# A change to a kernel

A Trainium2 kernel in Tile. Each change is traced through the code before it is run; then its result is given, and at the end why.

## The inputs

From the reference program:

~~~python
D_MODEL = 1024
BATCH = 1
SEQ = 1024
DEPTH = 2
DEC_BATCH = 8
DEC_SEQ = 4
PAST_LEN = 8192
PAGE_SIZE = 128
N_EVEN = (DEPTH + 1) // 2
N_ODD = DEPTH // 2
A_WIDTH = D_MODEL // 2
A_GROUP = 16
A_GROUPS = A_WIDTH // A_GROUP
A_STATE = 64
S5_MIN_STEP = 1e-3
S5_MAX_STEP = 1e-1
B_WIDTH = D_MODEL // 2
B_EXPAND = 128
B_HEADS = B_WIDTH // B_EXPAND
B_KDIM = B_EXPAND
B_VDIM = B_WIDTH // B_HEADS
B_CHUNK = 16
EVEN_SPLITS = tuple(int(s) for s in np.cumsum([A_WIDTH, A_WIDTH, B_WIDTH, B_WIDTH, B_WIDTH]))
EVEN_IN = 2 * A_WIDTH + 4 * B_WIDTH
C_HEAD = 64
C_HEADS = D_MODEL // C_HEAD
C_DECAY_LORA = max(32, int(round(1.8 * D_MODEL ** 0.5 / 32)) * 32)
C_AAA_LORA = max(32, int(round(1.8 * D_MODEL ** 0.5 / 32)) * 32)
C_MV_LORA = max(32, int(round(1.3 * D_MODEL ** 0.5 / 32)) * 32)
C_GATE_LORA = max(32, int(round(0.6 * D_MODEL ** 0.8 / 32)) * 32)
C_VRES_LAYERS = max(N_ODD - 1, 0)
DECAY_SCALE = math.exp(-0.5)
RMS_EPS = 1e-6
GN_EPS = 64e-5
~~~

The reference program's inputs, by name, type and shape:

~~~text
x_prompt: float32 [1, 1024, 1024]
x_sample: float32 [8, 4, 1024]
state_ssm_re: float32 [1, 8, 32, 64]
state_ssm_im: float32 [1, 8, 32, 64]
state_hgrn: float32 [1, 8, 4, 128, 128]
state_wkv: float32 [1, 8, 16, 64, 64]
state_shift: float32 [1, 8, 1024]
norm_w: float32 [2, 1024]
final_norm_w: float32 [1024]
even_w_in: float32 [1, 1024, 3072]
even_w_out: float32 [1, 1024, 1024]
ssm_lambda_re: float32 [1, 32, 64]
ssm_lambda_im: float32 [1, 32, 64]
ssm_log_step: float32 [1, 32]
ssm_b_re: float32 [1, 32, 64, 16]
ssm_b_im: float32 [1, 32, 64, 16]
ssm_c_re: float32 [1, 32, 16, 64]
ssm_c_im: float32 [1, 32, 16, 64]
ssm_d: float32 [1, 32, 16]
ssm_glu_w: float32 [1, 512, 512]
ssm_glu_b: float32 [1, 512]
hgrn_lower_bounds: float32 [1, 512]
hgrn_norm_w: float32 [1, 128]
rw_mix: float32 [1, 6, 1024]
rw_w_rkvz: float32 [1, 4, 1024, 1024]
rw_w0: float32 [1, 1024]
rw_w1: float32 [1, 1024, 64]
rw_w2: float32 [1, 64, 1024]
rw_a0: float32 [1, 1024]
rw_a1: float32 [1, 1024, 64]
rw_a2: float32 [1, 64, 1024]
rw_v0: float32 [0, 1024]
rw_v1: float32 [0, 1024, 32]
rw_v2: float32 [0, 32, 1024]
rw_g1: float32 [1, 1024, 160]
rw_g2: float32 [1, 160, 1024]
rw_k_k: float32 [1, 1024]
rw_k_a: float32 [1, 1024]
rw_r_k: float32 [1, 16, 64]
rw_ln_w: float32 [1, 1024]
rw_ln_b: float32 [1, 1024]
rw_w_o: float32 [1, 1024, 1024]
~~~

## The kernel

This version passes the check below. Parts that the changes do not touch are left out, as marked.

~~~python
import math
from contextlib import ExitStack, contextmanager
import concourse.bass as bass
import concourse.tile as tile
from concourse import mybir
from concourse.masks import make_identity
F32 = mybir.dt.float32
F32R = mybir.dt.float32r
U32 = mybir.dt.uint32
I32 = mybir.dt.int32
AF = mybir.ActivationFunctionType
ALU = mybir.AluOpType
# ... lines 13 to 17 left out
KT = D // 128
CH = 352
NCH = 3
UN = 2
# ... lines 22 to 27 left out
class Builder:
    def __init__(self, tc, I, O, dbg=None):
# ... lines 30 to 33 left out
        self.stagger, self.lead, self.rate, self.rate1 = 4, 4, 1.25, 2.0
# ... lines 35 to 52 left out
    def split(self, hi, lo, x, lo_pool=False):
        self.nc.scalar.activation(hi, x, AF.Copy)
        e = self.nc.gpsimd if lo_pool else self.nc.vector
        e.tensor_tensor(out=lo, in0=x, in1=hi.bitcast(F32), op=ALU.subtract)
    def weights(self, src, nk, m=128, name="w", q=None):
# ... lines 58 to 62 left out
        self.split(wh, wl, ws)
        return wh, wl
    def dense(self, w, xh, xl, out, m=128):
        wh, wl = w
        nk = len(xh)
        for c in range(NCH):
            c0 = c * CH
            ps = self.pp.tile([128, CH], F32, tag="d", name="dps", bufs=2)
            for k in range(nk):
                a, b = xh[k][:, c0:c0 + CH], xl[k][:, c0:c0 + CH]
# ... lines 73 to 75 left out
            with self.tc.high_priority():
# ... lines 77 to 103 left out
    def load_x(self, xp):
# ... lines 105 to 123 left out
        xh, xl = [], []
        for k in range(KT):
# ... lines 126 to 130 left out
            a = self.xx.tile([128, NT], F32R, tag="xh", name="xh", bufs=8)
            b = self.xx.tile([128, NT], F32R, tag="xl", name="xl", bufs=8)
            self.split(a, b, xn)
            xh.append(a)
            xl.append(b)
        return xh, xl
    def proj_in(self, xh, xl, order):
        nc = self.nc
        W = self.I["even_w_in"][0]
        for m in order:
# ... lines 141 to 149 left out
            self.dense(w, xh, xl, out)
# ... lines 151 to 165 left out
    def s5_params(self, keep, sp):
# ... lines 167 to 244 left out
        while k < 8:
# ... lines 246 to 282 left out
        for tr, ti, n in ((jr, ji, 16), (ir, ii, 8)):
# ... lines 284 to 288 left out
            while 2 * k < n:
# ... lines 290 to 308 left out
        for t, (x, y) in ((self.h0, ("re", "im")), (self.h0s, ("im", "re"))):
            for q in range(2):
                st = sp.tile([128, 128], F32, tag="st", name="st", bufs=2)
                for c, nm in ((0, x), (64, y)):
                    self.dma(st[:, c:c + 64], I[f"state_ssm_{nm}"][0, 4 * q:4 * q + 4].rearrange("b g p -> (b g) p"))
                ps = self.pp.tile([128, 128], F32, tag="x", name="hps", bufs=6)
                nc.tensor.transpose(ps, st, self.ident)
# ... lines 316 to 423 left out
    def s5_finish(self, sp):
# ... lines 425 to 427 left out
        ft = sp.tile([128, 128], F32, tag="st", name="st", bufs=2)
# ... lines 429 to 431 left out
        for q in range(2):
            ps = self.pp.tile([128, 128], F32, tag="x", name="fps", bufs=6)
            nc.tensor.transpose(ps, self.sfin[:, 4 * q:4 * q + 4, :].rearrange("p b g -> p (b g)"), self.ident)
            ft = sp.tile([128, 128], F32, tag="st", name="st", bufs=2)
# ... lines 436 to 601 left out
    def split_tiles(self, tiles):
        xh, xl = [], []
        for k, x in enumerate(tiles):
            a = self.xx.tile([128, NT], F32R, tag="xh", name="xh", bufs=8)
            b = self.xx.tile([128, NT], F32R, tag="xl", name="xl", bufs=8)
            self.split(a, b, x, lo_pool=k % 2 == 1)
            xh.append(a)
            xl.append(b)
        return xh, xl
# ... lines 611 to 631 left out
    def proj_out(self, sp, W, src, res, out_d, name):
# ... lines 633 to 638 left out
        xh, xl = self.split_tiles(cat)
        for m in range(KT):
# ... lines 641 to 643 left out
            self.dense(w, xh, xl, lambda ps, c0, n: V.tensor_tensor(
# ... lines 645 to 647 left out
    def l1_pools(self, st):
        P = lambda name, **kw: st.enter_context(self.tc.tile_pool(name=name, bufs=1, **kw))
        self.pp, self.wp, self.xx, self.ev = P("l1ps", space=PSUM), P("l1w"), P("l1x"), P("l1e")
        self.prep, self.ch = P("pre"), P("chn")
    def PS(self, *sh):
        return self.pp.tile([128, *sh], F32, tag="m", name="m", bufs=2)
    def weights2(self, src, nk, m=128, name="w"):
        with self.tc.high_priority():
            wh = self.wp.tile([128, nk, m], F32R, tag="wh", name=f"{name}h", bufs=2)
            wl = self.wp.tile([128, nk, m], F32R, tag="wl", name=f"{name}l", bufs=2)
            for k in range(0, nk, 4):
                ws = self.wp.tile([128, 4, m], F32, tag="ws", name=f"{name}s", bufs=2)
                if isinstance(src, tuple):
                    for i, x in enumerate(src):
# ... lines 662 to 664 left out
                self.split(wh[:, k:k + 4], wl[:, k:k + 4], ws)
        return wh, wl
    def stage(self, tag, *sh, dt=F32):
        return self.prep.tile([128, *sh], dt, tag=tag, name=tag, bufs=2 if tag in ("ek", "es", "ea", "er") else 1)
    def bank(self):
        return self.pp.tile([128, 512], F32, tag="d", name="dps", bufs=4)
    def dense2(self, w, xs, cuts, out, m=128):
        wh, wl = w
        ps = [self.bank() for _ in cuts]
        for k, (a, b) in enumerate(xs):
            for p, (c0, n) in zip(ps, cuts):
                for i, (u, v) in enumerate(((wh, a), (wh, b), (wl, a))):
                    self.nc.tensor.matmul(p[:m, :n], u[:, k, :], v[:, c0:c0 + n], start=k == 0 and i == 0,
                                          stop=k == len(xs) - 1 and i == 2)
        with self.tc.high_priority():
            for p, (c0, n) in zip(ps, cuts):
                out(p[:m, :n], c0, n)
    def norm1(self, hf):
# ... lines 683 to 703 left out
        for p0, q in cuts:
            ps = self.bank()
            nc.tensor.matmul(ps[:, :q], self.ones, acc[:, p0:p0 + q], start=True, stop=True)
            A.activation(rs[:, p0:p0 + q], ps[:, :q], AF.Sqrt, bias=self.eps, scale=1.0 / D)
        V.reciprocal(out=rs[:, :n], in_=rs[:, :n])
        for k, x in enumerate(self.xn):
# ... lines 710 to 717 left out
                G.tensor_copy(x[:, 0:1], self.edge[:, k:k + 1])
                G.tensor_copy(self.last[:, k, 0:1], x[:, 512:513])
                G.tensor_copy(self.last[:, k, 1:9].unsqueeze(2), smp[:, :, NS:NS + 1])
            else:
                G.memset(x[:, 0:1], 0.0)
                G.tensor_copy(self.edge[:, k:k + 1], x[:, 512:513])
            if "xn1" in self.dbg:
                self.nc.sync.dma_start(self.dbg["xn1"][k, :, c0:c0 + 512], x[:, 1:513])
        if hf:
            lo = self.stage("BK", KT, 128)
            for q in range(2):
                ps = self.PS(4, 128)
                for j in range(4):
                    nc.tensor.transpose(ps[:9, j], self.last[:, 4 * q + j], self.ident)
                self.evac(lo[:9, 4 * q:4 * q + 4], ps[:9], 512)
            lf = lo[:].rearrange("p k f -> p (k f)")
            self.dma(self.O["p_shift"][0], lf[0:1])
            self.dma(self.O["s_shift"][0], lf[1:9])
    def l1_constants(self, kp):
        nc, V = self.nc, self.nc.vector
        K = lambda name, *sh: kp.tile([128, *sh], F32, name=name)
        self.edge, self.last, self.sh = K("edge", KT), K("last", KT, 9), K("sh", KT, NB)
        self.omix = K("omix", 6 * KT)
        V.tensor_scalar(out=self.omix, in0=self.mix, scalar1=-1.0, scalar2=1.0, op0=ALU.mult, op1=ALU.add)
        sl = self.stage("BK", KT, 128)
        self.dma(sl[:8].rearrange("p k f -> p (k f)"), self.I["state_shift"][0])
        ps = self.PS(KT, NB)
        for k in range(KT):
            nc.tensor.transpose(ps[:, k], sl[:8, k], self.ident[:8, :8])
        self.evac(self.sh, ps, KT * NB)
        self.rs1 = K("rs1", 544)
        V.memset(self.rs1, 1.0)
        V.memset(self.rs1[:, 0:512].rearrange("p (n c) -> p n c", c=64)[:, :, 0:1], 0.0)
        V.memset(self.rs1[:, 512:544].rearrange("p (b t) -> p b t", t=NS)[:, :, 0:1], 0.0)
        self.SA = [K(f"SA{p}", 64) for p in range(KT)]
    def pair(self, n):
        return [self.xx.tile([128, 544], F32R, tag=t, name=t, bufs=self.nxh) for t in ("xh", "xl")]
    def cut(self, t, n, m=128):
        h, l = self.pair(n)
        self.split(h[:m, :n], l[:m, :n], t[:m, :n])
        return h, l
    def mixed(self, hf, m):
        V, A = self.nc.vector, self.nc.scalar
        c0, n, cuts = HALF[hf]
        xs = []
        with self.tc.high_priority():
            for k, x in enumerate(self.xn):
                j = m * KT + k
                c, o = self.mix[:, j:j + 1], self.omix[:, j:j + 1]
                xh, xl = self.pair(n)
                for p0 in (0, 256):
                    t, y = (self.ev.tile([128, 288], F32, tag=g, name=g, bufs=2) for g in ("mt", "mx"))
                    A.activation(t[:, 0:256], x[:, 1 + p0:257 + p0], AF.Copy, scale=o)
                    V.scalar_tensor_tensor(out=y[:, 0:256], in0=x[:, p0:p0 + 256], scalar=c, in1=t[:, 0:256],
                                           op0=ALU.mult, op1=ALU.add)
                    q = 256
                    if hf and p0:
                        smp = x[:, 513:553].rearrange("p (b t) -> p b t", t=NS + 1)
                        s3 = lambda t: t[:, 256:288].rearrange("p (b t) -> p b t", t=NS)
# ... lines 777 to 783 stand in the diff
        src = self.I["rw_g2"][0, :, 128 * t:128 * t + 128]
        T = lambda tag, dt: self.wp.tile([128, 2, 128], dt, tag=tag, name=tag, bufs=2)
        with self.tc.high_priority():
            ws, wh, wl = T("w2s", F32), T("w2h", F32R), T("w2l", F32R)
            self.dma2(ws[:, 0], src[0:128])
            self.dma2(ws[0:32, 1], src[128:160])
            self.split(wh[:, 0], wl[:, 0], ws[:, 0])
            self.split(wh[0:32, 1], wl[0:32, 1], ws[0:32, 1])
            self.evac(wh[32:64, 1], ws[0:32, 1], 128)
            self.evac(wh[64:96, 1], wl[0:32, 1].bitcast(F32), 128)
        return wh, wl
    def product(self, ps, w, x, c0, n, first, last):
        (wh, wl), (xh, xl) = w, x
        cs = slice(c0, c0 + n)
        self.nc.tensor.matmul(ps, wh, xh[:, cs], start=first, stop=False)
        self.nc.tensor.matmul(ps, wh, xl[:, cs], start=False, stop=False)
        self.nc.tensor.matmul(ps, wl, xh[:, cs], start=False, stop=last)
    def evt(self, name="ev"):
        return self.ev.tile([128, 544], F32, tag="ev", name=name, bufs=3)
    def l1_first(self, hf):
        nc, I, V, A = self.nc, self.I, self.nc.vector, self.nc.scalar
        c0, n, cuts = HALF[hf]
        cs = slice(c0, c0 + n)
        lo = self.evt("lora")
        for nm, m, r0 in (("w", 1, 0), ("a", 4, 64)):
            xs = self.mixed(hf, m)
            w = self.weights2(I[f"rw_{nm}1"][0], KT, m=64)
            self.dense2(w, xs, cuts, (lambda ps, q0, q: A.activation(lo[0:64, q0:q0 + q], ps, AF.Tanh)) if nm == "w" else
                        (lambda ps, q0, q: A.activation(lo[64:128, q0:q0 + q], ps, AF.Copy)), m=64)
            yield
        wa = self.cut(lo, n)
        wh, wl = self.weights2((I["rw_w2"][0], I["rw_a2"][0]), KT)
        for m in range(KT):
            for r0, bias, dst, name in ((0, self.w0, self.sw_d, "sw"), (64, self.a0, self.a_d, "aa")):
                rs, ev = slice(r0, r0 + 64), self.evt()
                for q0, q in cuts:
                    ps = self.bank()[:, :q]
                    self.product(ps, (wh[rs, m], wl[rs, m]), (wa[0][rs], wa[1][rs]), q0, q, True, True)
                    A.activation(ev[:, q0:q0 + q], ps, AF.Sigmoid, bias=bias[:, m:m + 1])
                self.dma2(dst[m][:, cs], ev[:, :n])
                self.dump(name, ev, (m, slice(0, 128), cs))
            yield
        for j, m, dst, name in ((0, 0, self.r_d, "r"), (1, 2, self.k_d, "k"), (2, 3, self.v_d, "v")):
            xs = self.mixed(hf, m)
            for t in range(KT):
                w = self.weights2(I["rw_w_rkvz"][0, j, :, 128 * t:128 * t + 128], KT)
                ev = self.evt()
                self.dense2(w, xs, cuts, lambda ps, q0, q: self.evac(ev[:, q0:q0 + q], ps, q))
                self.dma2(dst[t][:, cs], ev[:, :n])
                if name in self.dbg:
                    self.dma(self.dbg[name][t][:, cs], ev[:, :n])
                if name == "k":
# ... lines 836 to 841 stand in the diff
        c0, n, cuts = HALF[hf]
        xs = self.mixed(hf, 5)
        gs = []
        for r0, m in ((0, 128), (128, 32)):
            w = self.weights2(I["rw_g1"][0, :, r0:r0 + m], KT, m=m)
            t = self.evt("gl")[:, :n]
# ... lines 848 to 854 stand in the diff
                A.activation(g[0:32], t[0:32], AF.Copy)
                V.tensor_tensor(out=g[32:64], in0=t[0:32], in1=g[0:32].bitcast(F32), op=ALU.subtract)
                A.activation(g[64:96], t[0:32], AF.Copy)
            yield
        for t in range(KT):
            ms = slice(128 * t, 128 * t + 128)
            w = self.weights2(I["rw_w_rkvz"][0, 3, :, ms], KT)
            ev = self.evt()
            self.dense2(w, xs, cuts, lambda ps, q0, q: A.activation(ev[:, q0:q0 + q], ps, AF.Silu))
            wh, wl = self.second(t)
            for q0, q in cuts:
                ps = self.bank()[:, :q]
                self.product(ps, (wh[:, 0], wl[:, 0]), gs[0], q0, q, True, False)
# ... lines 868 to 873 stand in the diff
        K = lambda name, *sh, dt=F32: kp.tile([128, *sh], dt, name=name)
        vec = {}
        for nm in ("k_k", "k_a", "ln_w", "ln_b"):
            t = K(nm, KT)
            self.dma(t, I[f"rw_{nm}"][0].rearrange("(k p) -> p k", p=128))
            vec[nm] = t
        t = K("r_k", KT)
        self.dma(t, I["rw_r_k"][0].rearrange("(k h) n -> (h n) k", h=2))
        vec["r_k"] = t
        self.omka = K("omka", KT)
        V.tensor_scalar(out=self.omka, in0=vec["k_a"], scalar1=-1.0, scalar2=1.0, op0=ALU.mult, op1=ALU.add)
        self.rwv = vec
        self.blk, self.blkm = K("blk", 128), K("blkm", 128)
        for t, x in ((self.blk, 1.0), (self.blkm, 1.0 / 64)):
            V.memset(t, 0.0)
            V.memset(t[0:64, 0:64], x)
            V.memset(t[64:128, 64:128], x)
        self.cm = K("cm", 2, 64)
        for r in (0, 64):
            for j in range(2):
                G.affine_select(out=self.cm[r:r + 64, j], in_=self.ones[r:r + 64, 0:64], pattern=[[1, 64]],
                                compare_op=ALU.is_ge, fill=0.0, base=j - 1, channel_multiplier=-1)
        self.bm2 = K("bm2", NB)
        self.cms = K("cms", 2, 32)
        for r in (0, 32, 64, 96):
            o = self.bm2[r:r + 32]
            G.affine_select(out=o, in_=self.ones[r:r + 32, :NB], pattern=[[-NS, NB]], compare_op=ALU.is_ge, fill=0.0,
                            base=0, channel_multiplier=1)
            G.affine_select(out=o, in_=o, pattern=[[NS, NB]], compare_op=ALU.is_ge, fill=0.0, base=NS - 1, channel_multiplier=-1)
            for j in range(2):
                o = self.cms[r:r + 32, j]
                G.affine_select(out=o, in_=self.ones[r:r + 32, 0:32], pattern=[[1, 32]],
                                compare_op=ALU.is_ge, fill=0.0, base=j - 1, channel_multiplier=-1)
                V.tensor_tensor(out=o.rearrange("p (b t) -> p b t", t=NS), in0=o.rearrange("p (b t) -> p b t", t=NS),
                                in1=self.bm2[r:r + 32].unsqueeze(2).broadcast_to([32, NB, NS]), op=ALU.mult)
        self.gneps, self.lnb = K("gneps", 1), K("lnb", 1)
        V.memset(self.gneps, GN_EPS)
        V.memset(self.lnb, 16.0 * math.log(2.0))
        self.SM = [K(f"SM{i}", 5, 32) for i in range(KT)]
        self.PC = [K(f"PC{i}", 24) for i in range(KT)]
    def rwkv_pre(self, hf, p):
        nc = self.nc
        V, G, A = nc.vector, nc.gpsimd, nc.scalar
        T = lambda name, *sh, bufs=1: self.prep.tile([128, *sh], F32, tag=name, name=name, bufs=bufs)
        c1 = lambda t: t[:, p:p + 1]
        W = self.rwv
        SM, PC = self.SM[p], self.PC[p]
        c0, n, cuts = HALF[hf]
        gs = slice(c0, c0 + n)
        k, sw, a, r = (T(x, 544, bufs=2)[:, :n] for x in ("ek", "es", "ea", "er"))
        for t, d in ((k, self.k_d), (sw, self.sw_d), (a, self.a_d), (r, self.r_d)):
            self.dma(t, d[p][:, gs])
        ZR, BK = T("ZR", 8, 2, 64), T("BK", 8, 2, 64)
        t1, t2, t3, t4 = (T(f"e{i}", 544)[:, :n] for i in range(4))
        A.activation(t1, k, AF.Copy, scale=c1(W["k_k"]))
        A.activation(t2, t1, AF.Square)
        for q0, q in cuts:
            cs = slice(q0, q0 + q)
            ps = self.PS(q)
            nc.tensor.matmul(ps, self.blk, t2[:, cs], start=True, stop=True)
            V.tensor_scalar(out=t2[:, cs], in0=ps, scalar1=1e-24, scalar2=None, op0=ALU.max)
        A.activation(t2, t2, AF.Ln, scale=4294967296.0)
        A.activation(t2, t2, AF.Exp, scale=-0.5, bias=self.lnb)
        V.tensor_tensor(out=t1, in0=t1, in1=t2, op=ALU.mult)
        pr = lambda t: t[:, 0:512].rearrange("p (n c) -> p n c", c=64)
        V.tensor_tensor_scan(out=t3, data0=self.rs1[:, :n], data1=sw, initial=0.0, op0=ALU.mult, op1=ALU.add)
        V.tensor_tensor(out=t4, in0=t3, in1=sw, op=ALU.subtract)
        P = sw
        A.activation(P, t3, AF.Exp, scale=-CDEC)
        A.activation(t3, t3, AF.Exp, scale=CDEC)
        A.activation(t4, t4, AF.Exp, scale=-CDEC)
        A.activation(PC[:, 8 * hf:8 * hf + 8].unsqueeze(2), pr(P)[:, :, 63:64], AF.Copy)
        if hf:
            A.activation(PC[:, 16:24].unsqueeze(2), P[:, 512:544].rearrange("p (b t) -> p b t", t=NS)[:, :, NS - 1:NS], AF.Copy)
        def both(e, x, y, main, j):
            e.tensor_tensor(out=main, in0=pr(x), in1=pr(y), op=ALU.mult)
            if hf:
                e.tensor_tensor(out=SM[:, j], in0=x[:, 512:544], in1=y[:, 512:544], op=ALU.mult)
        both(V, t1, t4, ZR[:, :, 0], 0)
        V.tensor_tensor(out=t1, in0=t1, in1=a, op=ALU.mult)
        both(V, t1, t3, BK[:, :, 0], 3)
        A.activation(a, a, AF.Identity, scale=c1(W["k_a"]), bias=c1(self.omka))
        V.tensor_tensor(out=k, in0=k, in1=a, op=ALU.mult)
        both(V, k, t3, BK[:, :, 1], 4)
        both(V, r, P, ZR[:, :, 1], 1)
        V.scalar_tensor_tensor(out=r, in0=r, scalar=c1(W["r_k"]), in1=k, op0=ALU.mult, op1=ALU.mult)
        self.dma(self.rk_d[p][:, gs], r)
        self.dma(self.zr_d[p][:, 8 * hf:8 * hf + 8], ZR)
        self.dma(self.bk_d[p][:, 8 * hf:8 * hf + 8], BK)
        ps = self.PS(8, 64)
        for c in range(8):
            for h in range(2):
                hr = slice(64 * h, 64 * h + 64)
                nc.tensor.matmul(ps[hr, c], BK[hr, c, 0], ZR[hr, c, 0], start=True, stop=True)
        Nt = pr(t4)
        V.tensor_tensor(out=Nt, in0=ps, in1=self.cm[:, 0].unsqueeze(1).broadcast_to([128, 8, 64]), op=ALU.mult)
        self.dma(self.n_d[hf][p], Nt)
    def rwkv_inverse(self, hf, b):
        V, G, A = self.nc.vector, self.nc.gpsimd, self.nc.scalar
        T = lambda name, *sh: self.prep.tile([128, *sh], F32, tag=name, name=name, bufs=1)
        N, X, tm = T("sN", 32, 32), T("sX", 32, 32), T("sT", 272)
        for p in range(4):
            for i in range(2):
                for h in range(2):
                    q = 32 * p + 16 * i + 8 * h
                    src = self.n_d[hf][4 * b + p][64 * h + 32 * i:64 * h + 32 * i + 32, :, 32 * i:32 * i + 32]
                    self.dma(N[q:q + 8], src.rearrange("s c t -> c s t"))
        G.memset(X, 0.0)
        G.memset(X[:].rearrange("p s t -> p (s t)")[:, 0:1024:33], 1.0)
        E = V if (hf, b) in self.sub_dve else G
        for j in range(31):
            n = 31 - j
            w = tm[:, 0:(j + 1) * n].rearrange("p (s t) -> p s t", t=n)
            E.tensor_tensor(out=w, in0=X[:, 0:j + 1, j:j + 1].broadcast_to([128, j + 1, n]),
                            in1=N[:, j, j + 1:32].unsqueeze(1).broadcast_to([128, j + 1, n]), op=ALU.mult)
            E.tensor_tensor(out=X[:, 0:j + 1, j + 1:32], in0=X[:, 0:j + 1, j + 1:32], in1=w, op=ALU.subtract)
        G.dma_start(self.x_d[hf][b], X)
# ... lines 991 to 1023 stand in the diff
    def rwkv_load(self, hf, p, u, st):
        T = lambda name, *sh, bufs: self.ch.tile([128, *sh], F32, tag=name, name=name, bufs=bufs)
        c0, n, cuts = HALF[hf]
        cs = slice(8 * hf + UN * u, 8 * hf + UN * u + UN)
        ZR, BK, DT = T("ZR", UN, 2, 64, bufs=self.nzr), T("BK", UN, 2, 64, bufs=self.nbk), self.DT[self.unit % len(self.DT)]
        self.unit += 1
        self.dma(BK, self.bk_d[p][:, cs])
        self.dma(ZR, self.zr_d[p][:, cs])
        if u == 0:
            if hf:
                self.dma(self.SM[p][:, 2], self.v_d[p][:, SEQ:NT])
            st["y"] = T("y", 544, bufs=3)
        v = T("v", 64 * UN, bufs=self.nbk)
        self.dma(v, self.v_d[p][:, c0 + 64 * UN * u:c0 + 64 * UN * u + 64 * UN])
        x, xn = self.x_d[hf][p // 4], self.xn_d[hf][p // 4]
        q = lambda i, h: slice(32 * (p % 4) + 16 * i + 8 * h + UN * u, 32 * (p % 4) + 16 * i + 8 * h + UN * u + UN)
        DA = T("DA", 2, UN, 32, bufs=self.nbk)
        for h in range(2):
            self.dma(DA[:32, h], xn[q(0, h)].rearrange("q t s -> t q s"))
        for i in range(2):
            for h in range(2):
                o = 64 * h + 32 * i
                self.dma(DT[o:o + 32, :, 32 * i:32 * i + 32], x[q(i, h)].rearrange("c s t -> s c t"))
        st[u] = [ZR, BK, DT, DA, v]
    def rwkv_prep(self, hf, p, u, st):
        nc, pp = self.nc, self.pp
        V, G, A = nc.vector, nc.gpsimd, nc.scalar
        T = lambda name, *sh, bufs=1: self.ch.tile([128, *sh], F32, tag=name, name=name, bufs=bufs)
        PS = self.PS
        f2 = lambda t: t.rearrange("p a s -> p (a s)")
        ZR, BK, DT, DA, v = st[u]
        M, BT, L = T("M", UN, 2, 2, 64, bufs=4), T("BT", UN, 128, bufs=4), T("L", UN, 128, bufs=4)
        st[u] += [M, BT, L]
        G.memset(L[0:64], 0.0)
        pm = [PS(UN, 128) for h in range(2)]
        for c in range(UN):
            for h in range(2):
                hr = slice(64 * h, 64 * h + 64)
                nc.tensor.matmul(pm[h][:, c], f2(BK[hr, c]), f2(ZR[hr, c]), start=True, stop=True)
        for h in range(2):
            V.tensor_tensor(out=f3(M[:, :, h]), in0=pm[h], in1=f2(self.cm[:]).unsqueeze(1).broadcast_to([128, UN, 128]), op=ALU.mult)
        yield
        pt = PS(UN, 128)
        for c in range(UN):
            nc.tensor.transpose(pt[:, c], f2(BK[:, c]), self.ident)
        self.evac(BT, pt, 128 * UN)
        yield
        pt = PS(UN // 2, 128)
        for j in range(UN // 2):
            nc.tensor.transpose(pt[:, j], v[:, 128 * j:128 * j + 128], self.ident)
        for j in range(2):
            self.evac(L[64:128, j:UN:2], pt[64 * j:64 * j + 64], 64 * UN)
        yield
        Y1 = T("Y1", UN, 32, bufs=2)
        ps = PS(UN, 32)
        for h in range(2):
            o = 64 * h + 32
            for c in range(UN):
                nc.tensor.matmul(ps[o:o + 32, c], M[0:32, c, h, 0, 32:64], DA[0:32, h, c], start=True, stop=True)
        for h in range(2):
            self.evac(Y1[64 * h + 32:64 * h + 64], ps[64 * h + 32:64 * h + 64], 32 * UN)
        yield
        ps = PS(UN, 32)
        for h in range(2):
            o = 64 * h
            for c in range(UN):
# ... lines 1090 to 1093 left out
        yield
    def rwkv_chain(self, hf, p, st):
# ... lines 1096 to 1099 left out
        PC, y = self.PC[p], st["y"]
# ... lines 1101 to 1103 left out
        for u in range(8 // UN):
            ZR, BK, DT, DA, v, M, BT, L = st[u]
            Ss = []
            for c in range(UN):
                cc = 8 * hf + UN * u + c
# ... lines 1109 to 1125 left out
                Sn = T("St", 64, bufs=UN + 3) if hf or cc < 7 else self.SA[p]
# ... lines 1127 to 1131 left out
                if c < UN - 1:
                    yield
            py = self.PS(UN, 64)
            for c in range(UN):
# ... lines 1136 to 1141 left out
            self.evac(y[:, 64 * UN * u:64 * UN * u + 64 * UN], py[:].rearrange("p c t -> p (c t)"), 64 * UN)
            st["S"] = S
            st[u] = None
            yield
    def rwkv_tail(self, hf, p, st):
        nc, I, O = self.nc, self.I, self.O
        V, G, A = nc.vector, nc.gpsimd, nc.scalar
        c0, n, cuts = HALF[hf]
        c1 = lambda t: t[:, p:p + 1]
        W, y = self.rwv, st["y"][:, :n]
        if hf:
            pt = self.PS(128)
            nc.tensor.transpose(pt[:64], st["S"], self.ident)
            fs = self.ch.tile([128, 128], F32, tag="fs", name="fs", bufs=1)
            self.evac(fs[:64], pt[:64], 128)
            self.dma2(O["p_wkv"][0, 0, 2 * p:2 * p + 2].rearrange("h v k -> v h k"), fs[:64].rearrange("p (h k) -> p h k", h=2))
            yield
            yield from self.rwkv_sample(p, self.SM[p], self.PC[p], y)
        if "y_rw" in self.dbg:
            self.dma(self.dbg["y_rw"][p][:, c0:c0 + n], y)
        T = lambda name, dt=F32: self.prep.tile([128, 544], dt, tag=name, name=name, bufs=1 if name[1].isdigit() else 2)[:, :n]
        bon, v, g = T("ek"), T("es"), T("ea")
        for t, d in ((bon, self.rk_d), (v, self.v_d), (g, self.g_d)):
            self.dma2(t, d[p][:, c0:c0 + n])
        def within(x, ones, each):
            h, l = T("e0", F32R), T("e1", F32R)
            self.split(h, l, x, lo_pool=True)
            for q0, q in cuts:
                cs = slice(q0, q0 + q)
                ps = self.PS(q)
                nc.tensor.matmul(ps, ones, h[:, cs], start=True, stop=False)
                nc.tensor.matmul(ps, ones, l[:, cs], start=False, stop=True)
                each(cs, ps)
        within(bon, self.blkr, lambda cs, ps: V.tensor_tensor(out=v[:, cs], in0=v[:, cs], in1=ps, op=ALU.mult))
        within(y, self.blkmr, lambda cs, ps: V.tensor_tensor(out=y[:, cs], in0=y[:, cs], in1=ps, op=ALU.subtract))
        rst = T("e2")
        A.activation(rst, y, AF.Square)
        within(rst, self.blkmr, lambda cs, ps: A.activation(rst[:, cs], ps, AF.Ln, bias=self.gneps))
        A.activation(rst, rst, AF.Exp, scale=-0.5)
        V.scalar_tensor_tensor(out=y, in0=y, scalar=c1(W["ln_w"]), in1=rst, op0=ALU.mult, op1=ALU.mult)
        V.scalar_tensor_tensor(out=y, in0=y, scalar=c1(W["ln_b"]), in1=v, op0=ALU.add, op1=ALU.add)
        G.tensor_tensor(out=y, in0=y, in1=g, op=ALU.mult)
        self.dma2(self.o_d[p][:, c0:c0 + n], y)
        yield
    def rwkv_sample(self, p, SM, PC, y):
# ... lines 1187 to 1191 left out
        st = I["state_wkv"][0, :, 2 * p:2 * p + 2]
        SS = self.stage("ZR", 2, NB, 64)
        S0, Sk = SS[:, 0], self.prep.tile([128, NB, 128], F32, tag="sN", name="S0k", bufs=1)
        self.dma2(S0, st.rearrange("b h v k -> (h v) b k"))
        for h in range(2):
            self.dma2(Sk[:64, :, hrs[h]], st[:, h].rearrange("b v k -> v b k"))
# ... lines 1198 to 1202 left out
        PX = self.prep.tile([128, 2, NB, 64], F32, tag="sX", name="PB", bufs=1)
# ... lines 1204 to 1212 left out
        yield
# ... lines 1214 to 1220 left out
        yield
# ... lines 1222 to 1226 left out
        yield
# ... lines 1228 to 1236 left out
        yield
# ... lines 1238 to 1243 left out
        yield
        u = x
        for i in range(NS - 1):
# ... lines 1247 to 1252 left out
            yield
        for h in range(2):
            G.tensor_scalar(out=L[64 * h:64 * h + 32, hrs[h]], in0=u[64 * h:64 * h + 32], scalar1=-1.0, scalar2=None, op0=ALU.mult)
        yield
# ... lines 1257 to 1264 left out
        yield
    def l1_out(self, hf):
# ... lines 1267 to 1274 left out
        yield
        acc = self.stage("er", 544)
        hs = []
        for m in range(KT):
# ... lines 1279 to 1291 left out
            yield
        for i in range(5 if hf else 4):
            q = 128 if i < 4 else 32
            p0 = 128 * i
            ss = self.ev.tile([128, 1], F32, tag="ss", name="ss", bufs=2)
            ps = self.PS(1)
            nc.tensor.matmul(ps[:q], acc[:, p0:p0 + q], self.ones[:, 0:1], start=True, stop=True)
            V.tensor_copy(ss[:q], ps[:q])
            self.rstd_rows(ss[:q], q)
            for f in range(2):
                o = T("ev", 544, bufs=3)[:, 0:512]
                ps = self.bank()
                for j in range(4):
                    nc.tensor.transpose(ps[:q, 128 * j:128 * j + 128], hs[4 * f + j][:, p0:p0 + q], self.ident)
                if f:
                    A.activation(o[:q], ps[:q], AF.Copy, scale=ss[:q])
                else:
                    V.tensor_scalar(out=o[:q], in0=ps[:q], scalar1=ss[:q], scalar2=None, op0=ALU.mult)
                dst = (self.O["y_prompt"][0, c0 + p0:c0 + p0 + 128] if i < 4 else
                       self.O["y_sample"].rearrange("b t d -> (b t) d"))
                self.dma(dst[:, 512 * f:512 * f + 512], o[:q])
            yield
    def build(self):
        tc, nc, I = self.tc, self.nc, self.I
        dt = lambda name, shape: tc.dram_tile(shape, F32, name=name)
        self.xT_d = [dt(f"xT{k}", [128, NT]) for k in range(KT)]
        self.pr_d = {m: dt(f"pr{m}", [128, NT]) for m in range(4, 24)}
        self.u_d = [dt(f"u{m}", [128, 8, 144]) for m in range(4)]
        self.y_d = [dt(f"y{m}", [128, 8, 136]) for m in range(4)]
        self.cat_d = [dt(f"cat{m}", [128, NT]) for m in range(KT)]
        self.h1_d = [dt(f"h1{m}", [128, NT]) for m in range(KT)]
        self.o_d = [dt(f"o{m}", [128, NT]) for m in range(KT)]
        self.pc_d = [dt(f"pc{m}", [2, NB, 64]) for m in range(KT)]
        self.x_d = [[dt(f"xd{h}{m}", [128, 32, 32]) for m in range(2)] for h in range(2)]
        self.xn_d = [[dt(f"xnd{h}{m}", [128, 32, 32]) for m in range(2)] for h in range(2)]
        for nm in ("r", "k", "v", "sw", "a", "g"):
            setattr(self, f"{nm}_d", [dt(f"{nm}d{m}", [128, NT]) for m in range(KT)])
        self.n_d = [[dt(f"nd{h}{m}", [128, 8, 64]) for m in range(KT)] for h in range(2)]
        self.zr_d = [dt(f"zrd{m}", [128, 16, 2, 64]) for m in range(KT)]
        self.bk_d = [dt(f"bkd{m}", [128, 16, 2, 64]) for m in range(KT)]
        self.rk_d = [dt(f"rkd{m}", [128, NT]) for m in range(KT)]
        with tc.tile_pool(name="cst", bufs=1) as self.cp:
            self.constants()
            self.nw0, self.nw1 = self.vec(I["norm_w"][0], "nw0"), self.vec(I["norm_w"][1], "nw1")
            self.mix = self.vec(I["rw_mix"][0].rearrange("m f -> (m f)"), "mix")
            self.w0, self.a0 = self.vec(I["rw_w0"][0], "w0"), self.vec(I["rw_a0"][0], "a0")
            self.fw = self.vec(I["final_norm_w"], "fw")
            self.glub = self.vec(I["ssm_glu_b"][0], "glub")
            with tc.tile_pool(name="sm", bufs=1) as self.sm, self.dense_pools("a"):
                self.layer0()
            with tc.tile_pool(name="rwk", bufs=1) as rk, ExitStack() as st:
                self.l1_pools(st)
                self.rwkv_constants(rk)
                self.l1_constants(rk)
                self.layer1()
    def layer1(self):
        tc, nc = self.tc, self.nc
        self.unit = 0
        self.DT = [self.ch.tile([128, UN, 64], F32, name=f"DT{i}") for i in range(self.nzr + 1)]
        for t in self.DT:
            nc.gpsimd.memset(t, 0.0)
        self.blkr, self.blkmr = (self.ch.tile([128, 128], F32R, name=x) for x in ("blkr", "blkmr"))
        nc.vector.tensor_copy(self.blkr, self.blk)
        nc.vector.tensor_copy(self.blkmr, self.blkm)
        def run(*gs):
            left = [(0.0, 1.0 / r, g) for g, r in gs]
            while left:
                t, d, g = min(left, key=lambda x: x[0])
                left.remove((t, d, g))
                if next(g, self) is not self:
                    left.append((t + d, d, g))
# ... lines 1363 to 1372 stand in the diff
        with ExitStack() as st:
            P = lambda name, **kw: st.enter_context(self.tc.tile_pool(name=name + n, bufs=1, **kw))
            self.pp, self.wp, self.ev, self.xx = P("ps", space=PSUM), P("wp"), P("ev"), P("xx")
            yield
    def layer0(self):
        tc, I = self.tc, self.I
        with tc.tile_pool(name="x0", bufs=1) as xp:
            xh, xl = self.load_x(xp)
        self.proj_in(xh, xl, range(4))
        with tc.tile_pool(name="s5k", bufs=1) as kp:
            with tc.tile_pool(name="s5t", bufs=1) as tp:
                self.s5_params(kp, tp)
            with tc.tile_pool(name="s5", bufs=1) as sp:
                for m in range(4):
                    self.s5_quarter(sp, m)
                self.s5_finish(sp)
        self.proj_in(xh, xl, [b + h for h in range(4) for b in (8, 12, 16, 20)] + list(range(4, 8)))
        with tc.tile_pool(name="hgk", bufs=1) as kp, tc.tile_pool(name="hg", bufs=1) as sp:
            self.hgrn_constants(kp)
            for h in range(4):
                self.hgrn_head(sp, h)
        with tc.tile_pool(name="glu", bufs=1) as sp:
            self.glu(sp)
        with tc.tile_pool(name="po", bufs=1) as sp:
            self.proj_out(sp, I["even_w_out"][0], self.cat_d, self.xT_d, self.h1_d, "h1")
_INS = ["x_prompt", "x_sample", "state_ssm_re", "state_ssm_im", "state_hgrn", "state_wkv", "state_shift", "norm_w",
        "final_norm_w", "even_w_in", "even_w_out", "ssm_lambda_re", "ssm_lambda_im", "ssm_log_step", "ssm_b_re",
        "ssm_b_im", "ssm_c_re", "ssm_c_im", "ssm_d", "ssm_glu_w", "ssm_glu_b", "hgrn_norm_w", "rw_mix", "rw_w_rkvz",
        "rw_w0", "rw_w1", "rw_w2", "rw_a0", "rw_a1", "rw_a2", "rw_g1", "rw_g2", "rw_k_k", "rw_k_a", "rw_r_k",
        "rw_ln_w", "rw_ln_b", "rw_w_o"]
_OUTS = {"y_prompt": (1, 1024, 1024), "y_sample": (8, 4, 1024), "p_re": (1, 1, 32, 64), "p_im": (1, 1, 32, 64),
         "p_hgrn": (1, 1, 4, 128, 128), "p_wkv": (1, 1, 16, 64, 64), "p_shift": (1, 1, 1024), "s_re": (1, 8, 32, 64),
         "s_im": (1, 8, 32, 64), "s_hgrn": (1, 8, 4, 128, 128), "s_wkv": (1, 8, 16, 64, 64), "s_shift": (1, 8, 1024)}
def kernel(**inputs):
    import numpy as np
    from concourse import bacc
    from concourse.bass_utils import run_bass_kernel_spmd
    nc = bacc.Bacc("TRN2", target_bir_lowering=False, num_devices=1)
    arrays, I, O = {}, {}, {}
    for name in _INS:
        a = np.ascontiguousarray(inputs[name])
        arrays[f"in_{name}"] = a
        I[name] = nc.dram_tensor(f"in_{name}", a.shape, mybir.dt.from_np(a.dtype), kind="ExternalInput").ap()
    for name, shape in _OUTS.items():
        O[name] = nc.dram_tensor(f"out_{name}", shape, F32, kind="ExternalOutput").ap()
    with tile.TileContext(nc) as tc:
        Builder(tc, I, O).build()
    r = run_bass_kernel_spmd(nc, [arrays], core_ids=[0])
    return tuple(r.results[0][f"out_{name}"] for name in _OUTS)
~~~

## The check

Each version is built for the chip and then run in the instruction-level simulator with its race detector on. The run must end, and the outputs must be finite and agree with the reference within bounds. A version can fail by a data race, a semaphore race, a deadlock, NaN or inf, wrong values, a read of memory that it has not written, or a refusal by the build. The simulator fills memory that was never written with NaN and refuses most reads of bytes that still belong to an earlier tile. Tile gives a tile its slot at its first write; tiles of one tag take their slots in the order in which the code first writes them, while other ready work may be reordered; a deadlock over slots is found when the kernel is built.

## Change 1, to the kernel above

~~~diff
--- before.py
+++ after.py
@@ -777,7 +777,7 @@
                         A.activation(s3(t), smp[:, :, 1:5], AF.Copy, scale=o)
                         V.scalar_tensor_tensor(out=s3(y), in0=smp[:, :, 0:4], scalar=c, in1=s3(t), op0=ALU.mult, op1=ALU.add)
                         q = 288
-                    self.split(xh[:, p0:p0 + q], xl[:, p0:p0 + q], y[:, :q])
+                    self.split(xh[:, p0:p0 + q], xl[:, p0:p0 + q], y[:, :q], lo_pool=True)
                 xs.append((xh, xl))
         return xs
     def second(self, t):
@@ -836,6 +836,8 @@
                     self.rwkv_pre(hf, t)
                     if t % 4 == 3:
                         self.rwkv_inverse(hf, t // 4)
+                if name == "v" and hf:
+                    self.made["v"] += 1
                 yield
     def l1_gate(self, hf):
         nc, I, V, A = self.nc, self.I, self.nc.vector, self.nc.scalar
@@ -848,7 +850,8 @@
             self.dense2(w, xs, cuts, lambda ps, q0, q: A.activation(t[:m, q0:q0 + q], ps, AF.Sigmoid), m=m)
             if m == 128:
                 h, l = (self.ev.tile([128, 544], F32R, tag=x, name=x, bufs=1)[:, :n] for x in ("gh", "gl"))
-                self.split(h, l, t)
+                with self.tc.high_priority():
+                    self.split(h, l, t)
                 gs.append((h, l))
             else:
                 g = self.ev.tile([128, 544], F32R, tag="gs", name="gs", bufs=1)[:, :n]
@@ -868,6 +871,8 @@
                 nc.tensor.matmul(ps, wh[0:96, 1], g[0:96, q0:q0 + q], start=False, stop=True)
                 V.tensor_tensor(out=ev[:, q0:q0 + q], in0=ev[:, q0:q0 + q], in1=ps, op=ALU.mult)
             self.dma2(self.g_d[t][:, c0:c0 + n], ev[:, :n])
+            if hf:
+                self.made["g"] += 1
             yield
     def rwkv_constants(self, kp):
         nc, G, V, I = self.nc, self.nc.gpsimd, self.nc.vector, self.I
@@ -991,33 +996,40 @@
         Xn = T("sN", 32, 32)
         A.activation(Xn, X[:].rearrange("q s t -> q t s"), AF.Copy)
         G.dma_start(self.xn_d[hf][b], Xn)
-    def chains(self, hf):
+    def chains(self):
         so, lead = self.stagger, self.lead
-        st = [dict() for _ in range(KT)]
-        prep = [[self.rwkv_prep(hf, p, u, st[p]) for u in range(8 // UN)] for p in range(KT)]
-        chain = [self.rwkv_chain(hf, p, st[p]) for p in range(KT)]
-        tail = [self.rwkv_tail(hf, p, st[p]) for p in range(KT)]
+        todo = [(hf, p) for hf in range(2) for p in range(KT)]
+        st = [dict() for _ in todo]
+        prep = [[self.rwkv_prep(hf, p, u, st[i]) for u in range(8 // UN)] for i, (hf, p) in enumerate(todo)]
+        chain = [self.rwkv_chain(hf, p, st[i]) for i, (hf, p) in enumerate(todo)]
+        tail = [self.rwkv_tail(hf, p, st[i]) for i, (hf, p) in enumerate(todo)]
         def advance(g, n=1000):
             for _ in range(n):
                 if next(g, self) is self:
                     return
-        for slot in range(-lead, so * (KT - 1) + 12):
-            for p in range(KT):
-                c = slot - so * p
+        N = len(todo)
+        for slot in range(-lead, so * (N - 1) + 12):
+            while any(hf and (c == -lead and self.made["v"] <= p or c == 8 and self.made["g"] <= p)
+                      for (hf, p), c in ((x, slot - so * i) for i, x in enumerate(todo))):
+                yield
+            for i, (hf, p) in enumerate(todo):
+                c = slot - so * i
                 if 0 <= c + lead < 8 and (c + lead) % UN == 0:
-                    self.rwkv_load(hf, p, (c + lead) // UN, st[p])
-            for p in range(KT):
-                c = slot - so * p
+                    self.rwkv_load(hf, p, (c + lead) // UN, st[i])
+            for i in range(N):
+                c = slot - so * i
                 if 0 <= c < 8:
-                    advance(prep[p][c // UN])
-                    advance(chain[p], 1)
-            for p in range(KT):
-                if slot - so * p >= 8:
-                    advance(tail[p], 4)
-            for p in range(KT):
-                c = slot - so * p
+                    advance(prep[i][c // UN])
+                    advance(chain[i], 1)
+            for i in range(N):
+                if slot - so * i >= 8:
+                    advance(tail[i], 4)
+            for i in range(N):
+                c = slot - so * i
                 if -UN <= c < 8 - UN:
-                    advance(prep[p][(c + UN) // UN], 6 // UN)
+                    advance(prep[i][(c + UN) // UN], 6 // UN)
+            if slot > so * (KT - 1) + 8:
+                self.half_done = True
             yield
         for g in tail:
             advance(g)
@@ -1363,10 +1375,15 @@
         self.norm1(0)
         run((self.l1_first(0), 1))
         run((self.l1_gate(0), 1))
+        self.half_done, self.made = False, {"v": 0, "g": 0}
         self.norm1(1)
-        run((self.l1_first(1), 1), (self.chains(0), self.rate))
-        run((self.l1_gate(1), 1), (self.chains(1), self.rate1))
-        run((self.l1_out(0), 1))
+        def second_half():
+            yield from self.l1_first(1)
+            yield from self.l1_gate(1)
+            while not self.half_done:
+                yield
+            yield from self.l1_out(0)
+        run((second_half(), 1), (self.chains(), self.rate))
         run((self.l1_out(1), 1))
     @contextmanager
     def dense_pools(self, n):
~~~

### Trace

1. The diff, in order.
   - `mixed`: the residual half of `split` moves from `nc.vector` to `nc.gpsimd`. It touches `xh`, `xl` and `mx`.
   - `l1_first`: counts `made["v"]` for hf=1. `l1_gate` puts the `gh`/`gl` split under high priority and counts `made["g"]`.
   - `chains`: one generator over 16 (hf, p) pairs, with waits on both counters and a flag `half_done`.
   - `layer1`: `second_half` runs `l1_first(1)`, `l1_gate(1)` and `l1_out(0)` beside `chains()`.

2. Is the new engine legal in `mixed`? `split` issues `e.tensor_tensor(out=lo, in0=x, in1=hi.bitcast(F32), op=ALU.subtract)`. Here `x` is `y[:, :q]` from `self.ev`, and `hi` and `lo` come from `self.xx`, both opened without `space=PSUM`. The Trainium skill's PSUM page bars GpSimd only from PSUM, and no operand is there. All 128 partitions are used, q is 256 or 288, and the shapes agree. `y` is written by Vector and `hi` by Scalar. The dependencies cross engines and are tracked on tiles. With hf=1, p0=256 and q=288, `s3(y)` fills columns 256:288 before `split` reads them, so no unwritten column is read. Each core reads its own partitions. Closed.

3. Can the high-priority split of `gh`/`gl` read early? `t` is filled by the `out` callback of `dense2` over all the cuts before the `split` line. Priority changes the choice among ready instructions, not the dependency. `gh` has bufs=1, and the second allocation, in `l1_gate(1)`, waits for the products of `l1_gate(0)`, which do not depend on it. Closed.

4. Do the counters exist before use? `l1_first(0)` tests `name == "v" and hf` with hf=0, and `l1_gate(0)` tests `if hf`. Neither touches `self.made`. It is set before `norm1(1)` and before either later generator starts. `half_done` is set on the same line. Closed.

5. Run the loop by hand: so=4, lead=4, N=16, and slots -4 to 71.
   - First trip, slot -4: i=0 has c=-4 and loads u=0. i=8 has c=-36, so nothing waits.
   - Slot -2: i=0 loads u=1 and preps u=0 by `6 // UN` = 3 steps. Slot -1: finish prep 0. Slot 0: load u=2, chain step 1.
   - Slot 28: i=8 has c=-4 and waits for `made["v"]` > 0.
   - Slot 40: i=8 has c=8 and waits for `made["g"]` > 0; i=11 has c=-4 and needs `made["v"]` > 3.
   - Slot 71: i=15 has c=11, its fourth tail visit.

   For half 1, `rwkv_load` reads `bk_d`, `zr_d`, `x_d`, `xn_d` and `v_d`. All but `v_d` are issued by `rwkv_pre` and `rwkv_inverse` in the k loop, which ends before v begins. The v counter rises after `self.dma2(dst[t][:, cs], ev[:, :n])`. Every producer is therefore written in the code before its reader, including the columns `v_d[p][:, SEQ:NT]` for `SM[p][:, 2]`.

6. Does a half 1 tail read `g_d` early? Its first visit is at c=8, and the while loop holds that slot until `made["g"]` > p. That increment follows `self.dma2(self.g_d[t][:, c0:c0 + n], ev[:, :n])`. Closed.

7. Can the two Python generators wait on each other for ever? `second_half` waits for `half_done` only after first and gate, so by then v and g are both 8 and no condition in `chains` is true. While `chains` yields, `run` gives turns to `second_half` by time. Both waits end.

8. Is `half_done` early? It is set after slot 37 (`slot > 4 * 7 + 8`). The tail of (0,7) is first visited at slot 36 with up to four steps. For hf=0 its only yield follows `self.dma2(self.o_d[p][:, c0:c0 + n], y)`, so `o_d[7]` is issued at slot 36. `l1_out(0)` can then read all eight.

9. State between halves. Chain (0,p) ends at slot 4p+7 and puts `Sn` for cc=7 in `self.SA[p]`. Chain (1,p) begins at slot 32+4p, so for p=0 the slots are 7 and 32. `PC` columns are apart: 0:8 for half 0, 8:24 for half 1. `SM` is used only for hf=1. Closed as far as printed.

10. Rings in `ch`. A unit loads at 4i-4+2u and is last used at 4i+2u+1, six slots. Two units are loaded per two slots, about six alive. Crossing from i=7 to i=8 keeps that spacing, so `DT`, `ZR` and `BK` see the count already met inside one half. `y` has bufs=3: chain i starts at 4i, and a half 1 tail needs about 12 steps, three visits, ending near 4i+10. Chain i+3 starts at 4i+12. `St` has UN+3=5, and a half 1 tail releases `st["S"]` at its first visit. A pause for `made` moves no order inside these rings, and the paused-for dense work uses no `ch` tag.

11. New overlap: `l1_out(0)` beside half 1 chains and tails. The second half takes 2+8+24+2+8 = 44 turns before it. At rate 1.25, about 55 chain trips are past, so it starts near slot 50. Its `acc = self.stage("er", 544)` takes one of two `er` slots. `rwkv_tail` uses `ek`, `es`, `ea` and e0 to e2, while the printed `er` user, `rwkv_pre`, is finished. `ev` is not used by the printed chain code. `self.PS(1)` and `self.bank()` are consumed before the next yield, so neither holds a PSUM slot while asking for a chain's result. PSUM: the printed tags take 4 `d` banks and 2 `m` banks.

12. Can `hs` collide? Eight results live across yields in `l1_out`. If they lay on `ek`/`es`/`ea`, tails between them could make a slot cycle. The lines that place `hs` and load its inputs are left out, and the printed part of `rwkv_sample` shows `ZR`, `sN` and `sX` only. No printed line makes a cycle, so this remains a risk, not a finding.

13. Space: no tag or shape is new, and the pools are unchanged.

14. Weighing. No certain fault appears. The riskiest new read is a half 1 tail's `g_d[p]`, closed by the `self.made["g"] <= p` test at c=8, and beside it `l1_out(0)` on `o_d[7]`, closed by `slot > so * (KT - 1) + 8`. The remaining doubt is a slot deadlock through the unseen `hs` tags. The forecast is a pass.

Verdict before the run: it passes the check (chance of passing: 73 in 100).

### Result

The version passed the check.

## Why change 1 passed

A near version produced NaN or inf:

~~~text
NonfiniteError: vd0_149 has 4096 nan elements, 100%
~~~

From that version to this one:

~~~diff
--- before.py
+++ after.py
@@ -837,4 +837,6 @@
                     if t % 4 == 3:
                         self.rwkv_inverse(hf, t // 4)
+                if name == "v" and hf:
+                    self.made["v"] += 1
                 yield
     def l1_gate(self, hf):
@@ -870,4 +872,6 @@
                 V.tensor_tensor(out=ev[:, q0:q0 + q], in0=ev[:, q0:q0 + q], in1=ps, op=ALU.mult)
             self.dma2(self.g_d[t][:, c0:c0 + n], ev[:, :n])
+            if hf:
+                self.made["g"] += 1
             yield
     def rwkv_constants(self, kp):
@@ -1006,4 +1010,7 @@
         N = len(todo)
         for slot in range(-lead, so * (N - 1) + 12):
+            while any(hf and (c == -lead and self.made["v"] <= p or c == 8 and self.made["g"] <= p)
+                      for (hf, p), c in ((x, slot - so * i) for i, x in enumerate(todo))):
+                yield
             for i, (hf, p) in enumerate(todo):
                 c = slot - so * i
@@ -1022,5 +1029,5 @@
                 if -UN <= c < 8 - UN:
                     advance(prep[i][(c + UN) // UN], 6 // UN)
-            if slot >= so * (KT - 1) + 12:
+            if slot > so * (KT - 1) + 8:
                 self.half_done = True
             yield
@@ -1369,5 +1376,5 @@
         run((self.l1_first(0), 1))
         run((self.l1_gate(0), 1))
-        self.half_done = False
+        self.half_done, self.made = False, {"v": 0, "g": 0}
         self.norm1(1)
         def second_half():
~~~

The place most easily broken is the first half 1 load in `chains`. `run` gives `second_half` turn j at time j and `chains` trip j at 0.8j. `l1_first(1)` uses turns 0 to 25 for w, a, the eight `sw`/`a` tiles, r and k, so `self.v_d[0]` is written in turn 26. Slot 28 is trip 32, at 25.6. Without a test it comes first.

There `rwkv_load` issues `self.dma(self.SM[p][:, 2], self.v_d[p][:, SEQ:NT])`, 128 partitions by 32 columns: the 4096 elements, all NaN, that the message counts in `vd0_149`. The first half had written only columns below 512.

The rule comes from the code order. Tile orders accesses as they are traced, so a read traced before its only write has no producer to wait for. In this version the while loop yields while `self.made["v"] <= p` at `c == -lead`, and the counter rises after the `dma2` into `dst[t]`. For p=0 the load is thus traced after turn 26.

Later loads stand at 25.6+3.2p against 26+p, so only p=0 was early. By the printed yields, `g_d[p]` is loaded in the tail's third visit, at 36.8+3.2p, against its write at 36+p, so the message shows nothing of the g test. On a chip the early read would return stale bytes (not run).

The trace in hindsight. Steps 5 and 7 decided it: the load at slot 28 is held for `made["v"]`, and the hold ends. 

Step 14 ranks `g_d[p]` as riskiest, but the near run broke on `v_d[0]`, and a count of the printed yields puts the g load after its write even without the test. Step 5 had the v guard but did not compute the times, 25.6 against 26, that make it necessary.

Step 12 rested on left-out lines for `hs`. The pass settles that no slot deadlock arises there, and that the changed order in steps 10 and 11 builds. Step 9 was closed only as far as printed, and the result bears it out in the simulator.

To carry over. When generators that write and read DRAM tiles are interleaved by rates, compute the turn of the first read and of its write, and check that a test on the producer's progress holds the reader back in tracing order.
